# A change to a kernel

A Trainium2 kernel in Tile for eight cores. Each change is traced through the code before it is run; then its result is given, and at the end why.

## The inputs

From the reference program:

~~~python
D_MODEL = 1024
BATCH = 1
SEQ = 512
DEPTH = 2
N_BRANCHES = 4
BRANCH_WIDTH = D_MODEL // 4
HEAD_DIM = 64
N_HEADS = BRANCH_WIDTH // HEAD_DIM
HGRN_CHUNK = 64
IDX_HEADS = 8
IDX_DIM = 32
TOPK_MAX = 256
Q_BLOCK = 128
ROPE_THETA = 10000.0
RWKV_W_LORA = 32
RWKV_A_LORA = 32
RWKV_V_LORA = 32
RWKV_G_LORA = 64
RWKV_COLS = 3 * BRANCH_WIDTH + RWKV_W_LORA + RWKV_A_LORA + RWKV_G_LORA
D_FF = 4 * D_MODEL
NORM_EPS = 1e-6
RWKV_GN_EPS = 64e-5
MASK_VALUE = -1e30
COL_SIZES = (
    BRANCH_WIDTH, BRANCH_WIDTH, BRANCH_WIDTH, BRANCH_WIDTH,
    BRANCH_WIDTH, BRANCH_WIDTH, BRANCH_WIDTH,
    IDX_HEADS * IDX_DIM, IDX_DIM, IDX_HEADS,
    RWKV_COLS,
    BRANCH_WIDTH, BRANCH_WIDTH, BRANCH_WIDTH, N_HEADS,
    N_BRANCHES * D_MODEL,
)
IN_COLS = sum(COL_SIZES)
kernel_name = 'hybrid_gated_hgrn2_dsa_rwkv7_fox'
F32 = jnp.float32
~~~

The reference program's inputs, by name, type and shape, before any split over the cores:

~~~text
x: bfloat16 [1, 512, 1024]
norm_mix_pre: bfloat16 [2, 1024]
norm_mix_post: bfloat16 [2, 1024]
norm_mlp_pre: bfloat16 [2, 1024]
norm_mlp_post: bfloat16 [2, 1024]
w_in: bfloat16 [2, 1024, 7852]
w_branch: bfloat16 [2, 4, 256, 1024]
w_out: bfloat16 [2, 1024, 1024]
hgrn_lb_logits: bfloat16 [2, 256]
hgrn_norm_w: bfloat16 [2, 64]
fox_f_bias: bfloat16 [2, 4]
rwkv_mu: bfloat16 [2, 896]
rwkv_w0: bfloat16 [2, 256]
rwkv_w2: bfloat16 [2, 32, 256]
rwkv_a0: bfloat16 [2, 256]
rwkv_a2: bfloat16 [2, 32, 256]
rwkv_g2: bfloat16 [2, 64, 256]
rwkv_k_k: bfloat16 [2, 256]
rwkv_k_a: bfloat16 [2, 256]
rwkv_r_k: bfloat16 [2, 4, 64]
rwkv_ln_w: bfloat16 [2, 256]
rwkv_ln_b: bfloat16 [2, 256]
rwkv_v0: bfloat16 [1, 256]
rwkv_v1: bfloat16 [1, 256, 32]
rwkv_v2: bfloat16 [1, 32, 256]
w_up: bfloat16 [2, 1024, 4096]
w_down: bfloat16 [2, 4096, 1024]
~~~

## The kernel

This version passes the check below. Parts that the changes do not touch are left out, as marked.

~~~python
import numpy as np
from concourse import mybir
import concourse.bass as bass
bf = mybir.dt.bfloat16
f32 = mybir.dt.float32
AF = mybir.ActivationFunctionType
OP = mybir.AluOpType
AX = mybir.AxisListType
G = [list(range(8))]
EPS = 1e-6
GN_EPS = 64e-5
NEG = -1e30
def input_shard_spec():
    c8 = ("core_a", "core_b", "hbm")
    c4 = ("core_a", "core_b")
    sp = {"x": (None, c8, None), "w_up": (None, None, c8), "w_down": (None, c8, None)}
    for n in ("hgrn_lb_logits", "rwkv_w0", "rwkv_a0", "rwkv_k_k", "rwkv_k_a", "rwkv_ln_w", "rwkv_ln_b", "rwkv_v0"):
        sp[n] = (None, c4)
    sp["rwkv_r_k"] = (None, c4, None)
    for n in ("rwkv_w2", "rwkv_a2", "rwkv_g2", "rwkv_v2"):
        sp[n] = (None, None, c4)
    return sp
# ... lines 23 to 47 left out
    def tab(dim):
        inv = 1.0 / (10000.0 ** (np.arange(0, dim, 2, dtype=np.float32) / dim))
        ang = np.arange(512, dtype=np.float32)[:, None] * inv[None].astype(np.float32)
        return np.cos(ang), np.sin(ang)
# ... lines 52 to 67 left out
def kernel(tc, ins, outs):
    nc = tc.nc
    V, S, T, P = nc.vector, nc.scalar, nc.tensor, nc.gpsimd
# ... lines 71 to 81 left out
    POOLS = {"R": psR, "A": psA, "H": psH, "Y": psY}
    def bank(tag, dt=f32, name="bank"):
        n = 512 if dt == f32 else 1024
        return POOLS[tag].tile([128, n], dt, name=name, tag="b" + tag)
    def tb(shape, dt, name, nb=2, tag=None):
        return wk.tile(shape, dt, name=name, tag=tag or name, bufs=nb)
# ... lines 88 to 95 left out
    xr = cst.tile([128, 512], f32, name="xr")
    xin = cst.tile([128, 512], bf, name="xin")
    for c in range(2):
        (nc.sync, nc.scalar)[c].dma_start(out=xin[64 * c:64 * c + 64, :], in_=ins["x"][0][:, 512 * c:512 * c + 512])
    K16 = cst.tile([128, c16.shape[1]], bf, name="K16")
    K32 = cst.tile([128, c32.shape[1]], f32, name="K32")
    gamt = {}
    def load_gam(i, nm, l, eng):
        gamt[i] = wp.tile([128, 512], bf, name="gam", tag="gam%d" % (i % 4))
        for c in range(2):
            eng.dma_start(out=gamt[i][64 * c:64 * c + 64, :],
                          in_=ins[nm][l, 512 * c:512 * c + 512].partition_broadcast(64))
# ... lines 108 to 122 left out
    rope = cst.tile([128, 192], f32, name="rope")
    cbH = cst.tile([128, 256], f32, name="cbH")
    cbB = cst.tile([128, 256], bf, name="cbB")
    mhalf = cst.tile([128, 4], f32, name="mhalf")
    P.memset(mhalf[:], -0.5)
    ones64 = cst.tile([128, 1], bf, name="ones64")
    P.memset(ones64[:], 1.0)
    qsc = cst.tile([128, 1], f32, name="qsc")
    P.memset(qsc[:], 1.0)
    P.memset(qsc[0:64, :], 0.125)
    nc3 = cst.tile([68, 512], bf, name="nc3")
    P.memset(nc3[:], 0.0)
    qbd = cst.tile([128, 4, 128], bf, name="qbd")
    P.memset(qbd[:], 0.0)
    iqbd = cst.tile([128, 2, 2, 128], bf, name="iqbd")
    P.memset(iqbd[:], 0.0)
    W = [dict(), dict()]
    w_in = ins["w_in"]
    wq = []
    NOSYNC = mybir.DependencyInfo(mybir.DependencyClass.NoSync, mybir.DependencyReason.DATA)
    SYNC = mybir.DependencyInfo(mybir.DependencyClass.Sync, mybir.DependencyReason.DATA)
    THR = [8]
    def wload(out, in_):
        depth = THR[0]
        ins_ = nc.sync.dma_start(out=out, in_=in_)
        if len(wq) >= depth:
            tc.add_manual_dep(ins_.ins, wq[-depth].ins.name, SYNC, reason="weight load pacing")
        wq.append(ins_)
    def kp(ap):
        return ap.rearrange("(k p) n -> p k n", p=128)
    def load_attn(l, parts):
        wi = w_in[l]
        if 0 in parts:
            W[l]["A"] = wp.tile([128, 8, 808], bf, name="wA", tag="wAo")
            W[l]["B"] = wp.tile([128, 8, 1024], bf, name="wB", tag="wBb")
# ... lines 158 to 167 left out
    def load_head(l, part):
        wi = w_in[l]
        if part == 0:
            W[l]["h"] = wp.tile([128, 8, 580], bf, name="wh", tag="wh")
        wh = W[l]["h"]
        if part == 0:
            wload(wh[:, :, 0:128], kp(wi[:, 2856:2984]))
        for o, so in (((128, 2344), (192, 2088), (256, 2600)), ((448, 512), (512, 768)), ((320, 256), (384, 0)))[part]:
            wload(wh[:, :, o:o + 64], kp(wi[:, bass.ds(nc.sync.snap(hoff + so), 64)]))
        if part == 1:
            wload(wh[:, :, 576:580], kp(wi[:, 3752:3756]))
    pb = cst.tile([128, 2, 16], bf, name="pb")
    pf = cst.tile([128, 2, 26], f32, name="pf")
    lz = cst.tile([128, 2, 128], bf, name="lz")
    lg = cst.tile([128, 2, 64], bf, name="lg")
    rows = cst.tile([128, 2, 3, 64], bf, name="rows")
    fbr = cst.tile([128, 2, 4], bf, name="fbr")
    v1 = cst.tile([128, 2, 32], bf, name="v1")
    v2 = cst.tile([64, 64], bf, name="v2")
    vab = cst.tile([128, 2, 64], bf, name="vab")
    wve = cst.tile([128, 8, 64], bf, name="wve")
    zab = cst.tile([64, 512], bf, name="zab")
    P.memset(zab[32:64, 0:1], 0.0)
    def load_params():
        lastA = [i_ for i_ in nc.cur_bb.bb.instructions if i_.engine == mybir.EngineType.Activation][-1]
        class sy:
            @staticmethod
            def dma_start(**kw):
                d_ = nc.scalar.dma_start(**kw)
                tc.add_manual_dep(d_.ins, lastA.name, NOSYNC, reason="after the first norm")
# ... lines 198 to 217 left out
        tmp = cst.tile([128, 1], f32, name="lbt")
        V.tensor_tensor(tmp[:], pf[:, 1, 8:9], pf[:, 1, 9:10], OP.subtract)
        S.activation(tmp[:], tmp[:], AF.Exp)
        V.tensor_scalar(tmp[:], tmp[:], 1.0, None, OP.add)
        V.reciprocal(pf[:, 1, 25:26], tmp[:])
    def load_params2():
        eng = nc.sync
        eng.dma_start(out=rows[:, :, 0, :], in_=ins["rwkv_ln_w"][:, :].partition_broadcast(128))
        eng.dma_start(out=rows[:, :, 1, :], in_=ins["rwkv_ln_b"][:, :].partition_broadcast(128))
        for l in range(2):
            eng.dma_start(out=rows[:, l, 2, :], in_=ins["hgrn_norm_w"][l].partition_broadcast(128))
        eng.dma_start(out=v1[:], in_=ins["rwkv_v1"][0].rearrange("(k p) n -> p k n", p=128))
        for i in range(2):
            eng.dma_start(out=v2[32 * i:32 * i + 32, :], in_=ins["rwkv_v2"][0])
    def v_eff():
        last_ = [i_ for i_ in nc.cur_bb.bb.instructions if i_.engine == mybir.EngineType.DVE][-1]
        for j in range(2):
            d_ = V.tensor_scalar(vab[:, j, 0:32], v1[:, j, :], pf[:, 1, 14 + j:15 + j], None, OP.mult)
            tc.add_manual_dep(d_.ins, last_.name, NOSYNC, reason="not in the first layer")
            d_ = V.tensor_scalar(vab[:, j, 32:64], v1[:, j, :], pf[:, 1, 12 + j:13 + j], None, OP.mult)
            tc.add_manual_dep(d_.ins, last_.name, NOSYNC, reason="not in the first layer")
        wv = tb([128, 8, 256], bf, "wv", 1, tag="gsend")
        wload(wv[:], kp(w_in[1][:, 2600:2856]))
        wvT = tb([128, 2, 1024], bf, "wvT", 1, tag="KT")
        for j in range(2):
            tp = bank("Y", bf, name="wvt")
# ... lines 244 to 251 left out
    def load_gate(l):
        wg = wp.tile([128, 8, 512], bf, name="wg", tag="wgu")
        for i in range(4):
            wload(wg[:, 2 * i:2 * i + 2, :], kp(w_in[l][256 * i:256 * i + 256, bass.ds(nc.sync.snap(pid * 512 + 3756), 512)]))
        W[l]["g"] = wg
    def load_merge(l):
        wb = wp.tile([128, 8, 1024], bf, name="wb", tag="wBb")
        wbs = ins["w_branch"][l].flatten_outer_dims()
        wo = wp.tile([128, 8, 1024], bf, name="wo", tag="wAo")
        for dst, s_ in ((wb, wbs), (wo, ins["w_out"][l])):
            for i in range(8):
                wload(dst[:, i:i + 1, :], kp(s_[128 * i:128 * i + 128, :]))
        W[l]["b"], W[l]["o"] = wb, wo
    def load_mlp(l):
        wu = wp.tile([128, 8, 512], bf, name="wu", tag="wgu")
        for i in range(4):
            wload(wu[:, 2 * i:2 * i + 2, :], kp(ins["w_up"][l][256 * i:256 * i + 256, :]))
        W[l]["u"] = wu
    def load_wd(l):
        wd = wp.tile([128, 4, 1024], bf, name="wd", tag="wd")
        for i in range(4):
            wload(wd[:, i:i + 1, :], kp(ins["w_down"][l][128 * i:128 * i + 128, :]))
        W[l]["d"] = wd
    def gams(l):
        load_gam(4 * l + 1, "norm_mix_post", l, nc.sync)
        load_gam(4 * l + 2, "norm_mlp_pre", l, nc.sync)
        load_gam(4 * l + 3, "norm_mlp_post", l, nc.sync)
        if l == 0:
            load_gam(4, "norm_mix_pre", 1, nc.sync)
    def allgather(out, in_, pat, stream=None):
        with tc.collective(replica_groups=G, shared_outs=[out], sems=1, stream=stream) as cc:
            (rv,) = cc.sems
            inc = cc.remote_dma_broadcast_einops(out, in_, remote_sem=rv, repeat=pat)
            cc.wait_inc(rv, inc, acquire=[out])
    def alltoall(out, in_, pat, stream=None, **kw):
        with tc.collective(replica_groups=G, shared_outs=[out], sems=1, stream=stream) as cc:
            (rv,) = cc.sems
            inc = cc.remote_dma_broadcast_einops(out, in_, remote_sem=rv, rearrange=pat, **kw)
            cc.wait_inc(rv, inc, acquire=[out])
    def rstd_of(src, scale_n, pre=None):
        sq = tb([128, 512], bf, "sq", 4, tag="n1")
        ss = rp.tile([128, 1], f32, name="ss", tag="ss")
        if pre is None:
            S.activation(sq[:], src, AF.Square, accum_out=ss[:])
        else:
            S.activation(sq[:], src, AF.Square, scale=pre[:], accum_out=ss[:])
        pt = bank("A", name="pss")
        T.matmul(pt[:, 0:1], lhsT=pairsum, rhs=ss[:], start=True, stop=True)
        r0 = rp.tile([128, 1], f32, name="r0", tag="r0")
        V.tensor_scalar(r0[:], pt[:, 0:1], 1.0 / scale_n, EPS, OP.mult, OP.add)
        r1 = rp.tile([128, 1], f32, name="r1", tag="r1")
        P.tensor_tensor(r1[:], r0[:], mhalf[:, 0:1], OP.pow)
        if pre is not None:
            P.tensor_tensor(r1[:], r1[:], pre[:], OP.mult)
        return r1
    def norm_T(gi, dst):
        r1 = rstd_of(xr[:], 1024.0)
        h = tb([128, 512], bf, "hn", 4, tag="n1")
        V.scalar_tensor_tensor(h[:], xr[:], r1[:], gamt[gi][:], OP.mult, OP.mult)
        tp = bank("A", bf, name="tp")
        for j in range(4):
            T.transpose(tp[:, 128 * j:128 * j + 128], h[:, 128 * j:128 * j + 128], ident)
        V.tensor_copy(dst.rearrange("p (c j) t -> p j c t", c=2), tp[:, 0:512].rearrange("p (j c t) -> p j c t", j=4, c=2))
    def keep_warm(n, src):
        wm = bank("H", name="warm")
        for i in range(n):
            T.matmul(wm[:], lhsT=ident, rhs=src, start=True, stop=True)
    vfirst = cst.tile([128, 256], bf, name="vfirst")
    load_head(0, 0)
    P.memset(pb[:], 0.0)
    P.memset(lz[:], 0.0)
    P.memset(lg[:], 0.0)
    for l in range(2):
        nc.sync.dma_start(out=pb[0:64, l, 0:3], in_=ins["rwkv_mu"][l, 0:768].rearrange("(c q) -> q c", c=3)[bass.ds(hoff, 64)])
    THR[0] = 4
    load_attn(0, (0, 1))
    nc.sync.dma_start(out=K32[:, 128:384], in_=d32[:, 128:384])
    nc.sync.dma_start(out=rope[:], in_=drp[bass.ds(nc.sync.snap(pid * 128), 128), :])
    nc.sync.dma_start(out=fbr[:], in_=ins["fox_f_bias"][:, :].partition_broadcast(128))
    load_attn(0, (2, 3, 4, 5, 6, 7))
    load_head(0, 1)
    load_gate(0)
    load_head(0, 2)
    def later_loads():
        THR[0] = 3
        load_params2()
        nc.sync.dma_start(out=K32[:, 384:512], in_=d32[:, 384:512])
        nc.sync.dma_start(out=cbH[:], in_=dcb[bass.ds(nc.sync.snap(pid * 128), 128), :])
        nc.sync.dma_start(out=cbB[:], in_=dcb16[bass.ds(nc.sync.snap(pid * 128), 128), :])
        load_merge(0)
        gams(0)
        load_mlp(0)
    EC = float(np.exp(-0.5))
    HS = [slice(0, 64), slice(64, 128)]
    FILL = ("KAH", "K")
    SUF = "RKDdSGG" * 9 + "RKSB" * 8 + "RKSEe" * 14
    ORDER = ("R R R V R R A R R A A A H A A A H V R R H R H R H G G R G G G G R G G G R G G G R R K R G G K R G K K R G K R G K R K" + SUF,
             "A R A R A R V A R R A A A V R R H R V R H V R H V R G H G K R G K H G R G K H R G G K G G H R G K R G K R G K R G K" + SUF)
    FILL = ("KAH", "K")
    SUF = "RKDdSG" * 9 + "RKSB" * 8 + "RKSEe" * 14
    ORDER = ("R R R V R R A R R H G A G H G A G H G G A G G H R A G G A A H G G A H V R G G H R G G R G G R R G G R H R K R G K K R K K R K R K R K" + SUF,
             "A R A R A R V A R R A A A V R R H R V R H V R V H R G H G K R G K H G R K H R G K H R K R K R K" + SUF)
    FILL = ("KAH", "K")
    for l in range(2):
        w = W[l]
        wh = w["h"]
        def pc(i, rows_=slice(0, 128)):
            return pf[rows_, l, i:i + 1]
        hTs = tb([128, 8, 64], bf, "hTs", 4, tag="n1")
        norm_T(4 * l, hTs[:])
        if l == 0:
            load_params()
        hT = tb([128, 8, 8, 64], bf, "hT", 1)
        allgather(hT[:], hTs[:], "R p k t -> S p k R t")
        if l == 0:
            later_loads()
        rows3 = rows[:, l]
        B44 = [128, 4, 64]
        ysend = tb([64, 8, 128], bf, "ysend", 1)
        ysv = ysend[:].rearrange("p (b a) f -> p b a f", a=2)
        yT = tb([128, 2, 2, 64], bf, "yT", 1)
        nc_ = tb([36, 512], f32, "nc_", 1)
        grecv = tb([128, 8, 512], bf, "grecv", 1)
        g4 = grecv[:].rearrange("p (n e) f -> p n e f", e=2)
        N = {"exps": []}
        def proj2(tag, offs, name):
            pt = bank(tag, name=name)
            for k in range(8):
                for qi, o in enumerate(offs):
                    for hf in range(2):
                        T.matmul(pt[HS[hf], 256 * qi:256 * qi + 256], lhsT=wh[:, k, o:o + 64], rhs=hT[:, k, 4 * hf:4 * hf + 4, :],
                                 start=(k == 0 and qi == 0), stop=(k == 7), skip_group_check=True)
            return pt
        def shift_full(out, pt, omu, mu, name):
            tmp = tb([128, 512], f32, name, 4, tag="w2")
            S.activation(tmp[:], pt[:], AF.Copy, scale=omu)
            V.scalar_tensor_tensor(out[:, 1:512], pt[:, 0:511], mu, tmp[:, 1:512], OP.mult, OP.add)
            V.tensor_copy(out[:, 0:1], tmp[:, 0:1])
        def shift_st(out, p_, omu, mu, name):
            tmp = tb([128, 256], f32, name + "t", 13, tag="r1")
            ed = tb([128, 1], f32, name + "e", 1)
            S.activation(tmp[:], p_, AF.Copy, scale=omu)
            S.copy(ed[64:128, :], p_[0:64, 255:256])
            V.scalar_tensor_tensor(out[:, 1:256], p_[:, 0:255], mu, tmp[:, 1:256], OP.mult, OP.add)
            V.tensor_copy(out[0:64, 0:1], tmp[0:64, 0:1])
            V.scalar_tensor_tensor(out[64:128, 0:1], ed[64:128, :], mu[64:128, :], tmp[64:128, 0:1], OP.mult, OP.add)
        def thA():
            wA, wB = w["A"], w["B"]
            g1 = bank("A", name="g1")
            g2 = bank("A", name="g2")
            for dst, o, nA in ((g1, 0, 512), (g2, 512, 296)):
                for k in range(8):
                    T.matmul(dst[0:64, 0:nA], lhsT=hTs[:, k, :], rhs=wA[:, k, o:o + nA], start=(k == 0), stop=(k == 7))
                    T.matmul(dst[64:128, 0:512], lhsT=hTs[:, k, :], rhs=wB[:, k, o:o + 512], start=(k == 0), stop=(k == 7))
            yield
            def rope_ap(src, out, nh, half, co, tmpname):
                nr = src.shape[0]
# ... lines 409 to 412 left out
                C = rope[0:nr, co:co + 2 * half].rearrange("p (o a d) -> p o a d", o=1, a=2).broadcast_to([nr, nh, 2, half])
# ... lines 414 to 416 left out
                for a in range(2):
                    Sn = rope[0:nr, co + 2 * half + a * half:co + 2 * half + (a + 1) * half].rearrange("p (o d) -> p o d", o=1).broadcast_to([nr, nh, half])
                    V.tensor_tensor(m2v[:, :, a, :], x4[:, :, 1 - a, :], Sn, OP.mult)
                P.tensor_tensor(out, m1[:], m2[:], OP.add)
            qk = tb([128, 512], bf, "qk", 1)
            rope_ap(g1[:, 0:256], qk[:, 0:256], 4, 32, 0, "ra")
            S.activation(qk[:, 256:512], g1[:, 256:512], AF.Copy, scale=qsc[:])
            yield
            iqn = tb([64, 288], bf, "iqn", 1)
# ... lines 426 to 433 left out
            ikd = tb([64, 128], bf, "ikd", 1)
            V.tensor_copy(ikd[:].rearrange("p (r d) -> p r d", r=4), iqn[:, 256:288].unsqueeze(1).broadcast_to([64, 4, 32]))
            yield
            kTs = tb([128, 5, 64], bf, "kTs", 1)
# ... lines 438 to 453 left out
            yield
            N["KT"] = tb([128, 8, 5, 64], bf, "KT", 1)
            N["VF"] = tb([64, 8, 512], bf, "VF", 1)
            allgather(N["KT"][:], kTs[:], "R p k t -> S p R k t", stream="kv")
            allgather(N["VF"][:], vs[:], "R p f -> S p R f", stream="kv")
            yield
        def thR():
# ... lines 461 to 469 left out
            tg = tb([128, 512], f32, "tg", 4, tag="w2")
            tgi = S.activation(tg[64:128, :], xm2[64:128, :], AF.Tanh, scale=0.5)
            P.tensor_scalar(N["xl"][64:128, :], tg[64:128, :], 0.5, 0.5, OP.mult, OP.add)
            yield
# ... lines 474 to 480 left out
            zw = tb([128, 256], f32, "zw", 13, tag="r1")
            S.activation(zw[:], zz[:, 256:512], AF.Tanh, bias=pc(20), scale=0.5)
            zA = tb([128, 256], f32, "zA", 13, tag="r1")
            za_ = S.activation(zA[:], zz[:, 0:256], AF.Tanh, bias=pc(19), scale=0.5)
            pre = S.preload_act_table_set("natural_log_exp_and_others")
            tc.add_manual_dep(pre.ins, za_.ins.name, NOSYNC, reason="table order")
            tc.add_manual_dep(pre.ins, tgi.ins.name, NOSYNC, reason="table order")
# ... lines 488 to 494 left out
            kk2 = tb([128, 256], bf, "kk2", 1)
            S.activation(kk2[:], xk[:], AF.Square, scale=pc(5))
            ksp = bank("R", name="ksp")
            T.matmul(ksp[:, 0:256], lhsT=blk64, rhs=kk2[:], start=True, stop=True)
            yield
            krs = tb([128, 256], f32, "krs", 13, tag="r1")
            V.tensor_scalar(krs[:], ksp[:, 0:256], 1e-24, None, OP.max)
            S.activation(krs[:], krs[:], AF.Ln)
            S.activation(krs[:], krs[:], AF.Exp, scale=-0.5)
            kk = tb([128, 256], f32, "kk", 13, tag="r1")
            V.scalar_tensor_tensor(kk[:], xk[:], pc(5), krs[:], OP.mult, OP.mult)
# ... lines 506 to 513 left out
            E2 = tb([128, 256], f32, "E2", 13, tag="r1")
            S.activation(E2[:], cw[:], AF.Exp, scale=-1.0)
            E3 = tb([128, 256], f32, "E3", 13, tag="r1")
            S.activation(E3[:], cwp[:], AF.Exp)
            E1 = tb([128, 256], f32, "E1", 13, tag="r1")
            S.activation(E1[:], cw[:], AF.Exp)
            wc = tb([128, 4], f32, "wc", 1)
            S.activation(wc[:], cw[:].rearrange("p (n t) -> p n t", t=64)[:, :, 63], AF.Exp)
            yield
            k1 = tb([128, 256], f32, "k1", 13, tag="r1")
# ... lines 524 to 538 left out
            V.tensor_tensor(bar[:].rearrange("p a (n t) -> p a n t", t=64), kbh[:].rearrange("p a (n t) -> p a n t", t=64),
                            wc[:].rearrange("p (o n e) -> p o n e", o=1, e=1).broadcast_to([128, 2, 4, 64]), OP.mult)
            N["rkb"] = tb([128, 256], bf, "rkb", 1)
            rk0 = tb([128, 256], f32, "rk0", 13, tag="r1")
            P.tensor_tensor(rk0[:], xq[:], k1[:], OP.mult)
            P.tensor_scalar(N["rkb"][:], rk0[:], pc(7), None, OP.mult)
            yield
            B44 = [128, 4, 64]
            nat = {}
            X = tb([128, 4, 128], bf, "X", 2)
            for nm, srcf, dst in (("al", lambda g: ar[:, g, 0, :], X[:, :, 0:64]), ("bn", lambda g: bar[:, 1, 128 * g:128 * g + 128], None),
                                  ("kn", lambda g: bar[:, 0, 128 * g:128 * g + 128], None), ("vn", lambda g: N["vT"][:, 128 * g:128 * g + 128], None)):
                while nm == "vn" and "V" not in fin:
                    step("V")
                tn = bank("R", bf, name="tn" + nm)
# ... lines 554 to 560 left out
                S.copy(dst.rearrange("p (h g) d -> p g h d", h=2), tn[:, 0:256].rearrange("p (g h d) -> p g h d", g=2, h=2))
            N["vn"], kn, bn = nat["vn"], nat["kn"], nat["bn"]
            AB = tb([128, 4, 2, 128], bf, "AB", 1)
            AK = tb([128, 4, 2, 128], bf, "AK", 1)
            NN = tb([128, 4, 128], bf, "NN", 2)
            mm2 = m_upup.rearrange("p (o a t) -> p o a t", o=1, a=2).broadcast_to([128, 2, 2, 128])
            for which, dst in ((1, AB), (2, NN), (0, AK)):
                for hf in range(2):
# ... lines 569 to 576 left out
                    if which == 2:
                        V.tensor_tensor(NN[:, 2 * hf:2 * hf + 2, :], ab[:, 0:256].rearrange("p (g t) -> p g t", g=2), m_lo.unsqueeze(1).broadcast_to([128, 2, 128]), OP.mult)
                    else:
                        V.tensor_tensor(dst[:, 2 * hf:2 * hf + 2], ab[:].rearrange("p (g a t) -> p g a t", g=2, a=2), mm2, OP.mult)
            yield
            xp = bank("R", name="xp")
            for b in range(4):
                T.matmul(xp[:, 64 * b:64 * b + 64], lhsT=AK[:, b, 0, :], rhs=N["vn"][:, b, :], start=True, stop=True)
            V.tensor_copy(X[:, :, 64:128], xp[:, 0:256].rearrange("p (b d) -> p b d", b=4))
            cNT = lambda b: AB[:, b, 0, :]
            cNN = NN
            for j in range(6):
# ... lines 589 to 607 left out
                X = Xn
# ... lines 609 to 614 left out
            for c in range(2):
                cs_ = HS[c]
                for hf in range(2):
                    for g in range(2):
                        b = 2 * hf + g
                        T.matmul(mpb[c][HS[hf], 64 * g:64 * g + 64], lhsT=X[cs_, b, 0:64], rhs=bn[cs_, b, :], start=(g == 0), stop=True, skip_group_check=True)
                        T.matmul(mpb[c][HS[hf], 128 + 64 * g:192 + 64 * g], lhsT=kn[cs_, b, :], rhs=N["vn"][cs_, b, :], start=False, stop=False, skip_group_check=True)
                        T.matmul(mpb[c][HS[hf], 128 + 64 * g:192 + 64 * g], lhsT=bn[cs_, b, :], rhs=X[cs_, b, 64:128], start=False, stop=True, skip_group_check=True)
            yield
            MT = tb([128, 2, 2, 64], bf, "MT", 1)
            KV = tb([128, 2, 2, 64], f32, "KV", 1)
# ... lines 626 to 634 left out
            RT = tb([128, 2, 128], bf, "RT", 1)
            V.tensor_tensor(RT[:], rp_[:, 0:256].rearrange("p (g t) -> p g t", g=2), ar[:, :, 1, :], OP.add)
            yr = [bank("Y", name="yr%d" % hf) for hf in range(2)]
            for b in range(4):
                o_ = slice(64 * (b % 2), 64 * (b % 2) + 64)
                T.matmul(yr[b // 2][:, o_], lhsT=AK[:, b, 1, :], rhs=N["vn"][:, b, :], start=(b % 2 == 0), stop=False, skip_group_check=True)
                T.matmul(yr[b // 2][:, o_], lhsT=AB[:, b, 1, :], rhs=X[:, b, 64:128], start=False, stop=False, skip_group_check=True)
            yield
# ... lines 643 to 667 left out
            st = rp.tile([128, 12], f32, name="st", tag="st")
# ... lines 669 to 679 left out
            yield
            while "B" not in fin:
                step("B")
            yn2 = tb([128, 4, 64], f32, "yn2", 13, tag="r1")
# ... lines 684 to 690 left out
        def thV():
# ... lines 692 to 700 left out
            else:
# ... lines 702 to 716 left out
                V.tensor_scalar(nv0[:], pc(10), -1.0, None, OP.mult)
                S.activation(vt[:], zv2[:, 0:256], AF.Exp, bias=nv0[:], scale=-1.0)
                V.tensor_scalar(vt[:], vt[:], 1e34, None, OP.min)
                S.activation(vt[:], vt[:], AF.Ln, bias=1.0)
                S.activation(vt[:], vt[:], AF.Exp, scale=-1.0)
                yield
                vd = tb([128, 256], f32, "vd", 3, tag="v1")
# ... lines 724 to 727 left out
        def thB():
# ... lines 729 to 735 left out
                    T.matmul(gb[:, 128 + g:129 + g], lhsT=N["rkb"][HS[hf], 128 * g:128 * g + 128], rhs=ones64[HS[hf], :], start=True, stop=True)
                yield
                S.copy(N["gn"][:, 2 * hf:2 * hf + 2, :], gb[:, 0:128].rearrange("p (b d) -> p b d", b=2))
                V.tensor_copy(bo[:, 2 * hf:2 * hf + 2], gb[:, 128:130])
            yield
            N["zc"] = tb([128, 4, 64], f32, "zc", 13, tag="r1")
            P.tensor_tensor(N["zc"][:], N["vn"][:], bo[:].unsqueeze(2).broadcast_to(B44), OP.mult)
            P.tensor_tensor(N["zc"][:], N["zc"][:], rows3[:, 1:2, :].broadcast_to(B44), OP.add)
            P.tensor_tensor(N["zc"][:], N["zc"][:], N["gn"][:], OP.mult)
            P.tensor_tensor(N["gn"][:], N["gn"][:], rows3[:, 0:1, :].broadcast_to(B44), OP.mult)
            yield
        def thK():
            Wp = tb([128, 4, 64], bf, "Wp", 1)
            for p_ in range(4):
                P.tensor_scalar(Wp[:, p_, :], stackI, N["wcol"][:, p_:p_ + 1], None, OP.mult)
            Rs = []
            for p_ in range(4):
                sp = bank("A", name="sp")
                T.matmul(sp[:].rearrange("p (r t) -> p r t", r=8), lhsT=iqbd[:, p_ // 2, p_ % 2, :], rhs=N["KT"][:, :, 4, :], start=True, stop=True)
                yield
                R_ = tb([128, 512], bf, "R_", 4)
                S.activation(R_[:], sp[:], AF.Relu)
                Rs.append(R_)
            yield
            sc_ps = bank("A", name="sc_ps")
            for p_ in range(4):
                for hf in range(2):
                    T.matmul(sc_ps[64 * hf:64 * hf + 64, 0:256], lhsT=Wp[:, p_, :], rhs=Rs[p_][:, 256 * hf:256 * hf + 256], start=(p_ == 0), stop=(p_ == 3), skip_group_check=True)
            yield
            scH = tb([128, 256], f32, "scH", 5, tag="a1")
            V.tensor_tensor(scH[:], sc_ps[:, 0:256], cbH[:], OP.add)
            M8 = tb([128, 128], f32, "M8", 1)
            cur = [tb([128, 256], f32, "cur%d" % i, 5, tag="a1") for i in range(2)]
            prev = scH
            for i in range(16):
                yield
                V.max(M8[:, 8 * i:8 * i + 8], prev[:])
                if i < 15:
                    V.match_replace(cur[i % 2][:], M8[:, 8 * i:8 * i + 8], prev[:], -3e38)
                    prev = cur[i % 2]
            yield
            Ms = tb([128, 128], f32, "Ms", 1)
            V.tensor_copy(Ms[0:64, :], M8[64:128, ::-1])
            V.tensor_copy(Ms[64:128, :], M8[0:64, ::-1])
            V.tensor_tensor(Ms[:], Ms[:], M8[:], OP.max)
            kth = tb([128, 1], f32, "kth", 1)
            V.tensor_reduce(kth[:], Ms[:], AX.X, OP.min)
            V.tensor_scalar(kth[:], kth[:], -5e29, None, OP.max)
            N["mbH"] = tb([128, 256], bf, "mbH", 1)
            V.tensor_scalar(N["mbH"][:], scH[:], kth[:], NEG, OP.is_lt, OP.mult)
            yield
        def thH():
            N["hi"] = tb([128, 4, 64], bf, "hi", 1)
            N["hgr"] = tb([128, 4, 64], f32, "hgr", 8, tag="h1")
            N["hg"] = tb([128, 4, 64], f32, "hg", 8, tag="h1")
            nl = tb([128, 4, 4], f32, "nl", 1)
            for hf in range(2):
                N1 = bank("H", name="N1")
                for g in range(2):
                    b = 2 * hf + g
                    for k in range(8):
                        T.matmul(N1[:, 132 * g:132 * g + 132], lhsT=hT[:, k, 2 * b:2 * b + 2, :], rhs=wh[:, k, 448:580], start=(k == 0), stop=(k == 7))
                yield
                N1v = N1[:, 0:264].rearrange("p (b f) -> p b f", b=2)
                bs = slice(2 * hf, 2 * hf + 2)
                V.tensor_tensor(nl[:, bs, :], N1v[:, :, 128:132], fbr[:, l:l + 1, :].broadcast_to([128, 2, 4]), OP.add)
                V.tensor_copy(N["hi"][:, bs, :], N1v[:, :, 0:64])
                S.copy(N["hgr"][:, bs, :], N1v[:, :, 64:128])
            yield
            S.activation(nl[:], nl[:], AF.Exp, scale=-1.0)
            V.tensor_scalar(nl[:], nl[:], 1e34, None, OP.min)
            S.activation(nl[:], nl[:], AF.Ln, bias=1.0)
            yield
            cps = bank("H", name="cps")
            for b in range(4):
                T.matmul(cps[0:4, 128 * b:128 * b + 128], lhsT=nl[:, b, :], rhs=tri, start=(b == 0), stop=(b == 3), skip_group_check=True)
            yield
            S.copy(nc_[0:4, 0:128], cps[0:4, 0:128])
            for b in range(1, 4):
                S.activation(nc_[0:4, 128 * b:128 * b + 128], cps[0:4, 128 * b:128 * b + 128], AF.Identity, bias=nc_[0:4, 128 * b - 1:128 * b])
            P.tensor_copy(nc3[0:4, :], nc_[0:4, :])
            P.tensor_tensor(nc_[32:36, :], nc_[0:4, :], nc3[0:4, :], OP.subtract)
            P.tensor_copy(nc3[32:36, :], nc_[32:36, :])
            P.tensor_tensor(nc3[64:68, :], nc_[32:36, :], nc3[32:36, :], OP.subtract)
            N["nc3"] = True
            yield
            S.activation(N["hg"][:], N["hgr"][:], AF.Exp, scale=-1.0)
            P.tensor_scalar(N["hg"][:], N["hg"][:], 1e34, None, OP.min)
            S.activation(N["hg"][:], N["hg"][:], AF.Ln, bias=1.0)
            S.activation(N["hg"][:], N["hg"][:], AF.Exp, scale=-1.0)
            P.tensor_tensor(N["hg"][:], N["hg"][:], N["hgr"][:], OP.mult)
            P.tensor_tensor(N["hg"][:], N["hg"][:], rows3[:, 2:3, :].broadcast_to(B44), OP.mult)
            yield
        def thF(br, p_):
            mk = N["mbH"] if br == 0 else cbB
            lp = bank("A", name="lp")
            T.matmul(lp[:].rearrange("p (r t) -> p r t", r=8), lhsT=qbd[:, 2 * br + p_, :], rhs=N["KT"][:, :, 2 * br + p_, :], start=True, stop=False, skip_group_check=True)
            if br == 1:
                T.matmul(lp[:], lhsT=selC[0:68, 128 * p_:128 * p_ + 128], rhs=nc3[:], start=False, stop=False, skip_group_check=True)
            for hf in range(2):
                T.matmul(lp[:, 256 * hf:256 * hf + 256], lhsT=selD[hf], rhs=mk[:], start=False, stop=(hf == 1), skip_group_check=True)
            yield
            mx = rp.tile([128, 1], f32, name="mx", tag="mx")
            V.tensor_reduce(mx[:], lp[:], AX.X, OP.max, negate=True)
            yield
            pe = tb([128, 512], bf, "pe", 4)
            sm = rp.tile([128, 1], f32, name="sm", tag="sm")
            S.activation(pe[:], lp[:], AF.Exp, bias=mx[:], accum_out=sm[:])
            yield
            V.reciprocal(sm[:], sm[:])
            V.tensor_scalar(pe[:], pe[:], sm[:], None, OP.mult)
            yield
            tpp = bank("A", bf, name="tpp")
            for r in range(8):
                T.transpose(tpp[0:64, 128 * r:128 * r + 128], pe[:, 64 * r:64 * r + 64], ident)
            yield
            pT_ = tb([64, 8, 128], bf, "pT_", 2)
            S.copy(pT_[:], tpp[0:64, :].rearrange("p (r t) -> p r t", r=8))
            yield
            op = bank("H", name="op")
            for r in range(8):
                T.matmul(op[:, 0:128], lhsT=N["VF"][:, r, 256 * br + 128 * p_:256 * br + 128 * p_ + 128], rhs=pT_[:, r, :], start=(r == 0), stop=(r == 7))
            yield
            V.tensor_copy(yT[0:64, br, p_, :], op[0:64, 0:64])
            V.tensor_copy(yT[64:128, br, p_, :], op[64:128, 64:128])
            yield
        def thS():
            Tf = proj2("H", (320, 384), "Tfq")
            yield
            ee = tb([128, 256], f32, "ee", 8, tag="h1")
            S.activation(ee[:], Tf[:, 0:256], AF.Exp, scale=-1.0)
            qT = tb([128, 256], f32, "qT", 8, tag="h1")
            S.activation(qT[:], Tf[:, 256:512], AF.Copy, scale=0.125)
            V.tensor_scalar(ee[:], ee[:], 1e34, None, OP.min)
            yield
            ln1 = tb([128, 256], f32, "ln1", 8, tag="h1")
            S.activation(ln1[:], ee[:], AF.Ln, bias=1.0)
            lf = tb([128, 256], f32, "lf", 8, tag="h1")
            if l == 0:
                P.tensor_scalar(lf[:], ln1[:], -1.0, None, OP.mult)
            else:
                S.activation(lf[:], ee[:], AF.Ln, bias=1.0, scale=pc(25))
                P.tensor_tensor(lf[:], lf[:], ln1[:], OP.subtract)
            yield
            cs = tb([128, 256], f32, "cs", 8, tag="h1")
            V.tensor_tensor_scan(cs[:], d0, lf[:], 0.0, OP.mult, OP.add)
            yield
            kx = tb([128, 256], f32, "kx", 8, tag="h1")
            S.activation(kx[:], lf[:], AF.Exp)
            P.tensor_scalar(kx[:], kx[:], -1.0, 1.0, OP.mult, OP.add)
            csv = cs[:].rearrange("p (n t) -> p n t", t=64)
            mid = csv[:, :, 31]
            last = csv[:, :, 63]
            yield
            uu = tb([128, 256], f32, "uu", 8, tag="h1")
            uuv = uu[:].rearrange("p (n t) -> p n t", t=64)
            V.tensor_tensor(uuv, csv, csv[:, :, 31:32].broadcast_to([128, 4, 64]), OP.subtract)
            V.tensor_scalar(uu[:], uu[:], 80.0, -80.0, OP.min, OP.max)
            yield
            Bt = tb([128, 4], f32, "Bt", 1)
# ... lines 896 to 900 left out
            V.tensor_tensor(hd[:], Bt[:], mid, OP.subtract)
            S.activation(hd[:], hd[:], AF.Exp)
            yield
            dl = tb([128, 256], f32, "dl", 8, tag="h1")
            dlv = dl[:].rearrange("p (n t) -> p n t", t=64)
            P.tensor_tensor(dlv, Bt[:].unsqueeze(2).broadcast_to([128, 4, 64]), csv, OP.subtract)
            S.activation(dl[:], dl[:], AF.Exp)
            kb_ = tb([128, 256], bf, "kb_", 1)
            P.tensor_tensor(kb_[:], kx[:], dl[:], OP.mult)
            yield
            eb = tb([128, 256], f32, "eb", 8, tag="h1")
            S.activation(eb[:], uu[:], AF.Exp)
            qt_ = tb([128, 256], bf, "qt_", 1)
            P.tensor_tensor(qt_[:], qT[:], eb[:], OP.mult)
            S.activation(uu[:], uu[:], AF.Exp, scale=-1.0)
            yield
            kh_ = tb([128, 256], bf, "kh_", 1)
# ... lines 918 to 920 left out
            for hf in range(2):
# ... lines 922 to 925 left out
                yield
                V.tensor_tensor(ahs[:, 2 * hf:2 * hf + 2, :], ah[:, 0:256].rearrange("p (b t) -> p b t", b=2), m_upi.unsqueeze(1).broadcast_to([128, 2, 128]), OP.mult)
            yield
            tk = bank("H", bf, name="tk")
# ... lines 930 to 934 left out
            yield
            kv = tb([128, 64, 4], f32, "kv", 8, tag="h1")
            for c in range(2):
                kpb = bank("H", name="kpb")
# ... lines 939 to 944 left out
            yield
            dsc = tb([128, 64, 4], f32, "dsc", 8, tag="h1")
            P.tensor_copy(dsc[:, :, 1:4], hd[:, 1:4].unsqueeze(1).broadcast_to([128, 64, 3]))
            P.memset(dsc[:, :, 0:1], 0.0)
            hS = tb([128, 64, 4], bf, "hS", 1)
# ... lines 950 to 957 left out
            yss = rp.tile([128, 4], f32, name="yss", tag="yss")
            ysq = tb([128, 4, 64], f32, "ysq", 8, tag="h1")
            yhb = []
            for hf in range(2):
                yh = bank("H", name="yh")
                yhb.append(yh)
                for g in range(2):
                    b = 2 * hf + g
                    T.matmul(yh[:, 64 * g:64 * g + 64], lhsT=ahs[:, b, :], rhs=N["hi"][:, b, :], start=(g == 0), stop=False, skip_group_check=True)
                for g in range(2):
                    for c in range(2):
                        n = 4 * hf + 2 * g + c
                        if n == 0:
                            continue
                        st_ = Z4[64:128, :] if n == 4 else hS[HS[hf], :, (n - 1) % 4]
                        T.matmul(yh[HS[c], 64 * g:64 * g + 64], lhsT=qt_[HS[hf], 128 * g + 64 * c:128 * g + 64 * c + 64], rhs=st_, start=False, stop=True, skip_group_check=True)
                yield
                S.activation(ysq[:, 2 * hf:2 * hf + 2, :], yh[:, 0:128].rearrange("p (b v) -> p b v", b=2), AF.Square)
            yield
            V.tensor_reduce(yss[:], ysq[:], AX.X, OP.add)
            V.tensor_scalar(yss[:], yss[:], 1.0 / 64, EPS, OP.mult, OP.add)
            P.tensor_tensor(yss[:], yss[:], mhalf[:, 0:4], OP.pow)
            yield
            yn = tb([128, 4, 64], f32, "yn", 8, tag="h1")
            for hf in range(2):
                bs = slice(2 * hf, 2 * hf + 2)
                V.tensor_tensor(yn[:, bs, :], yhb[hf][:, 0:128].rearrange("p (b v) -> p b v", b=2), yss[:, bs].unsqueeze(2).broadcast_to([128, 2, 64]), OP.mult)
            yield
            for a in range(2):
                P.tensor_tensor(ysv[:, :, a, 0:64], yn[HS[a]], N["hg"][HS[a]], OP.mult)
            yield
        def thG():
            yield
            hTg = wp.tile([128, 8, 4, 128], bf, name="hTg", tag="wd")
            for k in range(8):
                P.tensor_copy(hTg[:, k].rearrange("p b (r j) -> p r b j", j=16), hT[:, k].rearrange("p r (b j) -> p r b j", j=16))
            gsend = tb([128, 4, 512], bf, "gsend", 1)
            for b in range(4):
                yield
                gp = bank("H", name="gp")
                for k in range(8):
                    if k in (2, 4, 6):
                        yield
                    T.matmul(gp[:], lhsT=hTg[:, k, b, :], rhs=w["g"][:, k, :], start=(k == 0), stop=(k == 7))
                yield
                S.copy(gsend[:, b, :], gp[:])
            load_wd(l)
            yield
            alltoall(grecv[0:64], gsend[:], "R (S j) b f -> S (b j) R f", stream="g")
            nc.sync.dma_start(out=g4[64:128, :, 0, :], in_=g4[0:64, :, 1, :])
            yield
        th = {"A": thA(), "R": thR(), "V": thV(), "B": thB(), "K": thK(), "H": thH(), "D": thF(1, 0), "d": thF(1, 1),
              "E": thF(0, 0), "e": thF(0, 1), "S": thS(), "G": thG()}
        fin = set()
        lastR = {}
        GATED = (mybir.EngineType.DVE, mybir.EngineType.PE, mybir.EngineType.Activation)
        def step(c):
            if c in fin:
                return
            if (c == "K" and "KT" not in N) or (c in "Ee" and "K" not in fin) or (c in "Dd" and ("nc3" not in N or "VF" not in N)) or (c == "B" and "vn" not in N):
                return
            n0 = len(nc.cur_bb.bb.instructions)
            try:
                next(th[c])
            except StopIteration:
                fin.add(c)
            new = list(nc.cur_bb.bb.instructions)[n0:]
            for i_ in new:
                e_ = i_.engine
                if isinstance(i_, mybir.InstActivation) and i_.func in (AF.Exp, AF.Ln):
                    N["exps"].append(i_)
                    if "pre" in N:
                        tc.add_manual_dep(i_, N["pre"].name, NOSYNC, reason="table order")
                if e_ not in GATED or isinstance(i_, mybir.InstDMACopy):
                    continue
                if c == "R":
                    lastR[e_] = i_
                elif c in FILL[l] and e_ in lastR:
                    tc.add_manual_dep(i_, lastR[e_].name, NOSYNC, reason="filler order")
        for c in ORDER[l]:
            if c in th:
                step(c)
        while len(fin) < len(th):
            for c in "AVKHDdSGBEe" + ("R" if "B" in fin or "vn" not in N else ""):
                step(c)
        yrecv = tb([64, 8, 128], bf, "yrecv", 4, tag="w2")
        alltoall(yrecv[:], ysend[:], "R p S f -> S p R f")
        for n in range(4):
            gt_ = S.activation(g4[:, n, 0, :], g4[:, n, 0, :], AF.Tanh, scale=0.5)
            for i_ in N["exps"]:
                tc.add_manual_dep(gt_.ins, i_.name, NOSYNC, reason="table order")
        yacT = tb([128, 2, 2, 64], bf, "yacT", 1)
        ya2 = tb([64, 2, 4, 64], bf, "ya2", 1)
        V.tensor_copy(ya2[:].rearrange("p a h d -> p h a d"), yrecv[:].rearrange("p (h e) (a d) -> p h e a d", e=2, a=2)[:, :, 0])
        ty = bank("R", bf, name="ty")
        for a in range(2):
            for p_ in range(2):
                T.transpose(ty[:, 64 * (2 * a + p_):64 * (2 * a + p_) + 64], ya2[:, a, 2 * p_:2 * p_ + 2, :], ident[0:64, 0:64])
        V.tensor_copy(yacT[:].rearrange("p a q t -> p (a q t)"), ty[:, 0:256])
        Gt = [tb([128, 512], bf, "Gt%d" % i, 4, tag="R_") for i in range(4)]
        for n in (3, 1, 0, 2):
            src = (lambda p_: yT[:, n // 2, p_, :]) if n in (1, 3) else (lambda p_: yacT[:, n // 2, p_, :])
            bp = bank("R", name="bp")
            for p_ in range(2):
                for hf in range(2):
                    T.matmul(bp[HS[hf], :], lhsT=src(p_), rhs=w["b"][:, 2 * n + p_, 512 * hf:512 * hf + 512], start=(p_ == 0), stop=(p_ == 1), skip_group_check=True)
            V.scalar_tensor_tensor(Gt[n][:], g4[:, n, 0, :], 1.0, bp[:], OP.add, OP.mult)
        mT = bank("H", name="mT")
        for bi, n in enumerate((3, 1, 0, 2)):
            for j in range(4):
                T.matmul(mT[:, 128 * j:128 * j + 128], lhsT=Gt[n][:, 128 * j:128 * j + 128], rhs=ident, start=(bi == 0 and j == 0), stop=(bi == 3 and j == 3), skip_group_check=True)
        mg = tb([128, 4, 2, 64], bf, "mg", 4, tag="n1")
        S.activation(mg[:].rearrange("p j h t -> p (j h t)"), mT[:], AF.Copy, scale=0.5)
        mo = bank("A", name="mo")
        for h in range(2):
# ... lines 1073 to 1099 left out
        rm2 = rp.tile([128, 1], f32, name="rm2", tag="rm2")
        V.tensor_tensor(rm2[:], rm[:], rm[:], OP.mult)
        keep_warm(14, h_u[:])
        uT = tb([128, 4, 512], bf, "uT", 1, tag="KT")
        for m in range(4):
            up = bank("AH"[m % 2], name="up")
# ... lines 1106 to 1109 left out
            V.tensor_tensor(uT[:, m, :], ur[:], ur[:], OP.mult)
        dsend = tb([128, 4, 2, 512], bf, "dsend", 1, tag="VF")
        drecv = tb([128, 8, 512], bf, "drecv", 1, tag="grecv")
        for hf in range(2):
# ... lines 1114 to 1136 left out
        else:
            for q in range(2):
                qs = slice(256 * q, 256 * q + 256)
                xo = tb([128, 256], bf, "xo", 4, tag="n1")
                V.tensor_tensor(xo[:], xr[:, qs], t2b[:, qs], OP.add)
                xa = tb([128, 8, 256], bf, "xa%d" % q, 1, tag=("gsend", "KT")[q])
                allgather(xa[:], xo[:], "R p f -> S p R f", stream="x%d" % q)
                for c in range(2):
# ... lines 1145 to 1149 left out
~~~

## The check

Each version is built for the chip and then run in the instruction-level simulator with its race detector on. The run must end, and the outputs must be finite and agree with the reference within bounds. A version can fail by a data race, a semaphore race, a deadlock, NaN or inf, wrong values, a read of memory that it has not written, or a refusal by the build. The simulator fills memory that was never written with NaN and refuses most reads of bytes that still belong to an earlier tile. Tile gives a tile its slot at its first write; tiles of one tag take their slots in the order in which the code first writes them, while other ready work may be reordered; a deadlock over slots is found when the kernel is built.

## Change 1, to the kernel above

~~~diff
--- before.py
+++ after.py
@@ -345,13 +345,8 @@
     HS = [slice(0, 64), slice(64, 128)]
     FILL = ("KAH", "K")
     SUF = "RKDdSGG" * 9 + "RKSB" * 8 + "RKSEe" * 14
-    ORDER = ("R R R V R R A R R A A A H A A A H V R R H R H R H G G R G G G G R G G G R G G G R R K R G G K R G K K R G K R G K R K" + SUF,
-             "A R A R A R V A R R A A A V R R H R V R H V R H V R G H G K R G K H G R G K H R G G K G G H R G K R G K R G K R G K" + SUF)
-    FILL = ("KAH", "K")
-    SUF = "RKDdSG" * 9 + "RKSB" * 8 + "RKSEe" * 14
-    ORDER = ("R R R V R R A R R H G A G H G A G H G G A G G H R A G G A A H G G A H V R G G H R G G R G G R R G G R H R K R G K K R K K R K R K R K" + SUF,
-             "A R A R A R V A R R A A A V R R H R V R H V R V H R G H G K R G K H G R K H R G K H R K R K R K" + SUF)
-    FILL = ("KAH", "K")
+    ORDER = ("R R R V R R A R R A A A H A A A A H V R R H R H R H G G R G G G G R G G G R G G G R R K R G G K R G K K R G K R G K R K" + SUF,
+             "A R A R A R V A R R A A A A V R R H R V R H V R H V R G H G K R G K H G R G K H R G G K G G H R G K R G K R G K R G K" + SUF)
     for l in range(2):
         w = W[l]
         wh = w["h"]
~~~

### Trace

1. The diff has one hunk. It removes the second FILL, SUF and ORDER assignments, which were the ones in force, and the repeated FILL. The first SUF, `"RKDdSGG" * 9 + "RKSB" * 8 + "RKSEe" * 14`, now applies, with two new ORDER strings. Only the order in which `step(c)` advances the generators changes, so the affected objects include the tags bH, bA and h1 and the dictionary N. FILL keeps its value `("KAH", "K")`.

2. Letters A. Old layer 0 holds eight A and the new one 1+3+4 = 8. In layer 1 the count goes from seven to eight. Lines of thA are left out, so its exact yield count is open. Does K then touch N["KT"] too early? `c == "K" and "KT" not in N` returns without stepping, so this closes.

3. Letters G. thG has 1 + 4*(1+3+1) + 2 = 23 printed yields, so 24 steps finish it. New layer 0 gives 2+4+3+3+2+1+1+1 = 17 before SUF and 18 in SUF. Its `hTg` shares tag "wd" with `load_wd(l)`, which is still called after the last read of hTg in the code. This closes.

4. Letters H, needed by thH. Its steps by hand:
   - step 1 allocates hi, hgr, hg and nl, and runs the first N1;
   - step 2 copies half 0 and runs the second N1;
   - step 3 copies half 1;
   - step 4 does the nl exp and ln;
   - step 5 does the cps matmuls;
   - step 6 writes nc3 and sets `N["nc3"] = True`;
   - step 7 writes `S.activation(N["hg"][:], N["hgr"][:], AF.Exp, scale=-1.0)`;
   - step 8 ends.

   Old layer 0 has eight H. New layer 0 reads "A A A H A A A A H V R R H R H R H G G", which is five, and no H follows. SUF contains no H either. thH therefore stands after cps until the final `while` loop.

5. D and d. Do they read nc3 too early? `"nc3" not in N` gates them, so all nine D and d letters of SUF are skipped. They run in the final loop after H, since "AVKHDdSGBEe" puts H first. This closes for D and d.

6. thS has no gate in `step`. It reads `N["hi"]` in the yh matmuls (written in H steps 2 and 3, so safe) and `N["hg"][HS[a]]` in its last product. Does S reach that line before H step 7? Printed yields before it: Tf 1, ee 2, lf 3, cs 4, kx 5, uu 6, hd 7, kb_ 8, uu exp 9, ah loop 10 and 11, after the loop 12, tk 13, kv 14, yh loop 15 and 16, after it 17, yss 18, yn 19. The product runs in S step 20, or a few later if left-out lines of thS yield. SUF gives S 9+8+14 = 31 steps. Step 20 is the third "RKSEe". At that point H has made five steps, so the code order is a read of N["hg"] first and its first write afterwards.

7. Could something else advance H in between? The printed drives inside generators are `step("V")` and `step("B")` in thR. Parts of thS and thB are left out and are not guessed at. N["hg"] already exists as a Python object from H step 1, so no KeyError stops the trace. The tile has no slot and no written bytes, and no earlier writer exists for dependency tracking to order the GPSIMD read behind. The suspicion stands.

8. Does the parked cps cause a slot deadlock? It holds one bH bank while S writes Tf, ah, tk, kpb and both yh. Its reader `S.copy(nc_[0:4, 0:128], ...)` needs the cps matmuls and a NOSYNC edge to lastR, and the printed R lines use banks R and Y. Bank counts and the bank of `gb` are left out. No cycle shows.

9. Layer 1 holds seven H in its new string, and step 7 writes hg before SUF begins, so S is safe there. The fault belongs to layer 0.

10. Weighing. Step 6 is fixed by trace order, on every schedule: `P.tensor_tensor(ysv[:, :, a, 0:64], yn[HS[a]], N["hg"][HS[a]], OP.mult)` precedes any write of hg in layer 0. The deadlock of step 8 is only possible. The forecast is a read of a tile never written; NaN in the output would be a later consequence.

Verdict before the run: it reads memory that it has not written, or goes out of bounds (chance of passing: 5 in 100).

### Result

The version read memory that it had not written, or went out of bounds.

~~~text
concourse.bass_interp.WorkerFailure: Worker process crashed during simulation: 1 (exit code 1), 2 (exit code 1), 3 (exit code 1), 4 (exit code 1), 5 (exit code 1), 6 (exit code 1), 7 (exit code 1), 8 (exit code 1)
Worker 1 raised RuntimeError: Attempt to read data for sbuf tensor hg_458 (id: 79) accessed memory that's potentially conflicting with
- dl_849 (line 87, id: 137)
(The other workers' errors are in this exception's `raised`, and on stderr.)
~~~

## Trying a fix

Step 6 found it: layer 0 has only five H letters, so the product in thS reads `hg_458` before H step 7 writes it. The message names `hg_458` as potentially conflicting with `dl_849`, another h1 tile. Two H letters before SUF supply the write; layer 1 already has seven.

~~~diff
--- before.py
+++ after.py
@@ -346,5 +346,5 @@
     FILL = ("KAH", "K")
     SUF = "RKDdSGG" * 9 + "RKSB" * 8 + "RKSEe" * 14
-    ORDER = ("R R R V R R A R R A A A H A A A A H V R R H R H R H G G R G G G G R G G G R G G G R R K R G G K R G K K R G K R G K R K" + SUF,
+    ORDER = ("R R R V R R A R R A A A H A A A A H V R R H R H R H G G R H G G G G R H G G G R G G G R R K R G G K R G K K R G K R G K R K" + SUF,
              "A R A R A R V A R R A A A A V R R H R V R H V R H V R G H G K R G K H G R G K H R G G K G G H R G K R G K R G K R G K" + SUF)
     for l in range(2):
~~~

H step 6 now writes nc3 and step 7 writes hg before SUF starts S. The first added H follows only two G steps, which take no bH bank, so cps is read before gp needs one. D and d again run inside SUF, where by the printed yields G has ended before both op banks are taken. Slots of h1 fill as in the passing version. Left-out bank counts and layer 1's earlier G remain the risk, a small one. Chance of passing: 86 in 100.

The patched version passed the check.

The run confirms that two H letters cure the fault: the patched version passed, though it was not run on a chip. It keeps the rest of the change and alters only the layer 0 string, to which it gives back two of the three H letters that the change took away. Step 8 of thH still falls to the final `while` loop and writes nothing. The order stays hand-kept; a condition for S in `step`, like the one for D and d but set only once step 7 has written hg, would be another way to put that write first. Neither letter was tested alone.

## Why change 1 failed

Tile, by the rule under "The check", gives a tile its slot at its first write, and a read issued before any write has no writer to wait for. Before the change, layer 0's eight H letters ended thH ahead of SUF; nothing in `step` held S back.

A chip would be harmed: by code order it would multiply yn by leftover bytes, whichever schedule is chosen.

The trace in hindsight. The forecast was right, for the right cause. Step 6 decided it, resting on the H count of step 4 and its own count of S steps; both hold on a recount. Steps 6 and 7 admitted left-out lines of thS and thB; the message bears out that none of them writes hg in time. The possible slot deadlock of step 8 did not occur: the build produced a program that was simulated. In the patched version `cps` is read before thG takes its first bH bank and before S starts, so that question no longer arises in layer 0.

To carry over. When a hand-written interleaving string changes, count each producer's letters up to the step that writes each shared tile, and check that every ungated consumer reaches its read later than that.
